# A change to a kernel

A Trainium2 kernel in raw Bass. Each change is traced through the code before it is run; then its result is given, and at the end why.

## The inputs

From the reference program:

~~~python
D_MODEL = 1024
BATCH = 1
SEQ = 256
DEPTH = 1
HEAD_DIM = 64
FOX_HEADS = 8
NSA_HEADS = 8
NSA_GROUPS = 2
NSA_HPG = NSA_HEADS // NSA_GROUPS
BRANCH_WIDTH = 512
N_BRANCH = 2
N_NSA_BRANCH = 3
ROPE_DIM = HEAD_DIM // 4
ROPE_THETA = 500000.0
Q_BLOCK = 128
CMP_LEN = 32
CMP_STRIDE = 16
CMP_HIDDEN = 2 * HEAD_DIM
SLC_LEN = 64
SLC_TOP = 16
WINDOW = 512
FORGET_BIAS_INIT = 4.0
FORCED_SCORE = 1e9
NEG_INF = -1e30
PEER_HEADS = 8
N_KEYS = 128
N_EXPERTS = N_KEYS * N_KEYS
PEER_QDIM = 256
PEER_TOPK = 16
PEER_CHUNK = 128
RMS_EPS = 1e-6
KV_WIDTH = NSA_GROUPS * HEAD_DIM
IN_SPLITS = (BRANCH_WIDTH, BRANCH_WIDTH, BRANCH_WIDTH, FOX_HEADS, BRANCH_WIDTH,
             KV_WIDTH, KV_WIDTH, KV_WIDTH, KV_WIDTH, KV_WIDTH, KV_WIDTH,
             NSA_HEADS * N_NSA_BRANCH, N_BRANCH * D_MODEL)
D_IN = sum(IN_SPLITS)
DELTA_HEAD_DIM = 128
DELTA_WIDTH = D_MODEL // 2
N_DELTA_HEADS = DELTA_WIDTH // DELTA_HEAD_DIM
SHORT_CONV = 5
CHUNK = 64
POOL_WINDOWS = (2, 4, 8, 16)
def setup_inputs(seed=0):
    out = dict(first_inputs(seed))
    for name, value in second_inputs(seed + 1).items():
        if name != "x":
            out[name + "_2"] = value
    return out
def setup_inputs(seed=0):
    import zlib
    import numpy as np
    out = dict(_drawn_inputs(seed))
    spreads = {}
    factors = {'norm_mix': 4.918,
     'fox_f_bias': 16.986,
     'nsa_cmp_pos': 7.747,
     'norm_ffn': 17.191,
     'norm_mix_w_2': 3.113,
     'head_norm_w_2': 5.809,
     'pool_scale_2': 4.03,
     'norm_ffn_w_2': 4.252,
     'norm_final_w_2': 8.081}
    for name, (base, spread) in spreads.items():
        noise = np.random.default_rng([zlib.crc32(name.encode()), seed]).standard_normal(out[name].shape)
        drawn = base * np.exp(spread * noise) if base else spread * noise
        out[name] = __import__('jax').numpy.asarray(drawn.astype(out[name].dtype))
    for name, factor in factors.items():
        out[name] = (out[name] * factor).astype(out[name].dtype)
    return out
~~~

## The kernel

This version passes the check below. Parts that the changes do not touch are left out, as marked.

~~~python
import concourse.bass as bass
from concourse import mybir
from contextlib import ExitStack
F32 = mybir.dt.float32
F32R = mybir.dt.float32r
U32 = mybir.dt.uint32
ALU = mybir.AluOpType
ACT = mybir.ActivationFunctionType
AX = mybir.AxisListType
P = 128
D = 1024
KB = D // P
S = 256
NT = S // P
HW = 1024
PW = 2048
BANK = 512
# ... lines 18 to 20 left out
TOPK = 16
NKEYS = 128
NEXP, CAP = 16, 32
EPS = 1e-6
# ... lines 25 to 28 left out
    def __init__(self, eng, sem, n=0):
        self.eng, self.sem, self.n = eng, sem, n
# ... lines 31 to 58 left out
def build_kernel(nc, A, out):
    ctx = ExitStack()
    with ctx:
        def sb(stack, name, shape, dt=F32):
            return stack.enter_context(nc.sbuf_tensor(name, shape, dt))
        stage_sems = []
        def lasting_sem(name):
            return ctx.enter_context(nc.semaphore(name))
        def sem(name):
            stage_sems.append(nc.alloc_semaphore(name))
            return stage_sems[-1]
# ... lines 70 to 74 left out
        ident = sb(ctx, "ident", [P, P])
# ... lines 76 to 78 left out
        ps = ctx.enter_context(nc.psum_tensor("ps", [P, 8, BANK], F32))
# ... lines 80 to 91 left out
        def link(eng, name, s):
            old = links.get(name)
            links[name] = Link(eng, s, old.n if old else 0)
            return links[name]
        class T:
            pass
        T.nc, T.A, T.ctx, T.sb, T.sem, T.link, T.ps = nc, A, ctx, sb, sem, link, ps
        T.chain_act, T.chain_dve = chain_act, chain_dve
        T.ident, T.h, T.gains, T.ss = ident, h, gains, ss
# ... lines 101 to 110 left out
        with nc.Block() as block:
# ... lines 112 to 117 left out
            def _(act):
                act.dma_start(gains[:, :, :], A["gains"]).then_inc(consts_loaded, 16)
                act.dma_start(ident[:, :], A["ident"]).then_inc(consts_loaded, 16)
# ... lines 121 to 138 left out
def front(T, name, gain, ring, g0, groups, small, refill, xs=None, late_gates=None):
    nc, ps, hT, h, ss = T.nc, T.ps, T.hT, T.h, T.ss
    sem = T.sem
    squares_done, mean_done, root_done, scaled = (sem(f"{name}_{s}") for s in ("squares", "mean", "root", "scaled"))
# ... lines 143 to 151 left out
    def pieces_of(eng, body):
        done = 0
# ... lines 154 to 167 left out
    with nc.Block() as block:
# ... lines 169 to 172 left out
        def _(act):
# ... lines 174 to 176 left out
            nc.scalar.activation(ss[:, 2:4], ss[:, 2:4], ACT.Sqrt).then_inc(root_done, 1)
# ... lines 178 to 185 left out
            for b in range(TB):
                act.wait_ge(bank_ready, b + 1)
                for kk in range(2):
                    k = 2 * b + kk
                    nc.scalar.activation(hT[:, k, :], ps[:, b, kk * S:(kk + 1) * S], ACT.Copy,
                                         scale=T.gains[:, gain, k:k + 1]).then_inc(bank_free, 1)
# ... lines 192 to 214 left out
        def _(dve):
            link = T.link(dve, "dve", T.chain_dve)
            dve.wait_ge(squares_done, NT)
            nc.vector.tensor_scalar(ss[:, 2:4], ss[:, 0:2], 1.0 / D, EPS, ALU.mult, ALU.add).then_inc(mean_done, 1)
# ... lines 219 to 226 left out
            if n_split:
                split_low(0, 0)
                split_low(1, 0)
                for b in range(TB):
                    dve.wait_ge(h_high, b + 1)
                    two = slice(2 * b, 2 * b + 2)
# ... lines 233 to 298 left out
def mixer1(T):
    nc, A, ps, sem = T.nc, T.A, T.ps, T.sem
    stack = ExitStack()
    sb = lambda name, shape: T.sb(stack, name, shape)
    h, hT, ident, ring = T.h, T.hT, T.ident, T.ring1
# ... lines 304 to 326 left out
    def small(pe, done):
# ... lines 328 to 334 left out
        last.then_inc(done, 1)
    gate_high, gate_low, gate_done, gate_kept = [sem(f"merge_{n}") for n in ("high", "low", "done", "kept")]
# ... lines 337 to 377 left out
    def gate_keep(act, pair):
        act.wait_ge(gate_done, 2 * pair + 2)
        at = MERGE + 2 * pair
        nc.scalar.activation(proj[:, at:at + 2, :].rearrange("p b s -> p (b s)"), ps[:, 7, :], ACT.Copy).then_inc(gate_kept, 1)
    def gate_keep_late(dve, pair):
        dve.wait_ge(gate_done, 2 * pair + 2)
        at = MERGE + 2 * pair
        nc.vector.tensor_copy(proj[:, at:at + 2, :].rearrange("p b s -> p (b s)"), ps[:, 7, :]).then_inc(gate_kept, 1)
    with nc.Block() as block:
# ... lines 387 to 454 left out
        def _(act):
# ... lines 456 to 461 left out
            nc.scalar.activation(ft[:, 2, :], ft[:, 2, :], ACT.Ln, bias=1.0).then_inc(fe_ready, 1)
# ... lines 463 to 477 left out
        def _(dve):
            link = T.link(dve, "dve", T.chain_dve)
            nc.vector.memset(kb[:, :, :, NCMP:], 0.0).then_inc(kb_ready, 1)
            for j in range(2):
                tok = proj[:, KC + j, :].rearrange("p (a b) -> p a b", b=16)
                for lh in range(2):
                    nc.vector.tensor_tensor(
# ... lines 485 to 487 left out
                        ALU.add).then_inc(kb_ready, 1)
            nc.vector.tensor_scalar(ft[:, 0, :], ps[:, 4, 0:S], fbias[:, 0:1], None, ALU.add).then_inc(fz_ready, 1)
# ... lines 490 to 520 left out
FOX, CMP, SLC, WIN = range(4)
def attention(T, stack, proj, vtok, gates, clog, kcmp, vcmp, causal, mask_cmp, sel8,
              gate_split_high, gate_split_low, gate_unit, gate_keep, gate_keep_late):
    nc, A, ps, sem = T.nc, T.A, T.ps, T.sem
# ... lines 525 to 544 left out
    with nc.Block() as block:
# ... lines 546 to 554 left out
        def _(pe):
# ... lines 556 to 558 left out
            def score(n):
# ... lines 560 to 564 left out
                for hp in range(2):
                    pair = 2 * hg + hp
# ... lines 567 to 592 left out
            def values(n):
# ... lines 594 to 597 left out
                done = sum(1 for u in units[:n] if u[2] in (FOX, WIN))
                if first and done:
                    pe.wait_ge(out_sb, done)
# ... lines 601 to 614 left out
        def _(dve):
            link = T.link(dve, "dve", T.chain_dve)
            def mask_max(n):
# ... lines 618 to 627 left out
                nc.vector.tensor_tensor(quad(x), sc(n)[:, :, :, 0:w],
                                        m.unsqueeze(1).unsqueeze(1).broadcast_to([P, 2, 2, w]), ALU.add).then_inc(masked, 1)
# ... lines 630 to 632 left out
            def normalise(n):
# ... lines 634 to 645 left out
                nc.vector.tensor_tensor(x, x, stat[:, n % LB, 3, :].unsqueeze(2).broadcast_to([P, 4, w]), ALU.mult).then_inc(p_ready, 1)
# ... lines 647 to 690 left out
def merge_and_peer(T):
    nc, A, ps, sem, ring = T.nc, T.A, T.ps, T.sem, T.ring1
    h, hT, ident = T.h, T.hT, T.ident
# ... lines 694 to 706 left out
    DIAGS, WQ = 8, 2 * HEADS
# ... lines 708 to 711 left out
    diag = carve(DIAGS, P)
# ... lines 713 to 715 left out
    ab, abf, i12 = carve(2, TOPK).bitcast(U32), carve(2, TOPK), carve(2, TOPK)
# ... lines 717 to 746 left out
    uses, turn, before = {}, [], []
# ... lines 748 to 759 left out
    dot_done, gelu_done, coef_ready, diag_ready, slot_free, peer_res = (sem(n) for n in (
# ... lines 761 to 774 left out
    f_high, f_low0, f_low, f_done, f_kept = (sem(f"mix2_{n}") for n in ("high", "first_low", "low", "done", "kept"))
# ... lines 776 to 781 left out
    with nc.Block() as block:
# ... lines 783 to 836 left out
        def _(pe):
# ... lines 838 to 916 left out
            def picks(j):
                for n in range(G * j, G * j + G):
                    t, first, last_pick = n // (PICKS // NT), n % (PICKS // NT) == 0, (n + 1) % (PICKS // NT) == 0
                    pe.wait_ge(diag_ready, n + 1)
# ... lines 921 to 1003 left out
        def _(act):
# ... lines 1005 to 1007 left out
            nc.scalar.activation(ssq[:, 12:13], ident[:, 0:1], ACT.Sqrt)
            def squares(t, b):
                act.wait_ge(res_done, 2 * t + b + 1)
                cols = slice(b * BANK, (b + 1) * BANK)
                nc.scalar.activation(xs[:, t, cols], h[:, t, cols], ACT.Square,
                                     accum_out=ssq[:, 2 * t + b:2 * t + b + 1]).then_inc(squares_done, 1)
            def root(t):
                act.wait_ge(mean_done, t + 1)
                nc.scalar.activation(ssq[:, 8 + t:9 + t], ssq[:, 6 + t:7 + t], ACT.Sqrt).then_inc(root_done, 1)
            def evacuate(t):
                act.wait_ge(bank_ready, 2 * t + 1)
                for k in range(4):
                    nc.scalar.activation(hT[:, k, tok(t)], ps[:, 2 * t, k * P:(k + 1) * P], ACT.Copy,
                                         scale=T.gains[:, 1, k:k + 1]).then_inc(h_act, 1)
# ... lines 1022 to 1051 left out
            def weights(u):
                act.wait_ge(max_ready, u + 1)
                nc.scalar.activation(expw[:, u % 3, :], top[:, u % 2, :], ACT.Exp, bias=low_max[:, u % 3, 0:1],
                                     accum_out=expsum[:, u % 3, 0:1]).then_inc(exp_done, 1)
            def second_root(t):
                act.wait_ge(fin_mean, t + 1)
                nc.scalar.activation(fss[:, t, 6:8], fss[:, t, 4:6], ACT.Sqrt).then_inc(fin_root, 1)
            def second_evacuate(t):
                act.wait_ge(fin_bank, 2 * t + 1)
                for k in range(4):
                    nc.scalar.activation(hT[:, k, tok(t)], ps[:, 4 * t, k * P:(k + 1) * P], ACT.Copy,
                                         scale=T.gains[:, 2, k:k + 1]).then_inc(fin_act, 1)
            def second_high(t):
                for b in range(2):
                    act.wait_ge((fin_act, fin_dve)[b], 4 * (t + 1))
                    four = slice(4 * b, 4 * b + 4)
# ... lines 1068 to 1073 left out
            def coefficients(i):
                j, n0, size = groups[i]
                u, some = n0 // TOPK, slice(n0 % TOPK, n0 % TOPK + size)
# ... lines 1077 to 1079 left out
                for n in range(n0, n0 + size):
                    if n >= DIAGS:
                        act.wait_ge(slot_free, n - DIAGS + 1)
                    nc.scalar.activation(diag[:, n % DIAGS, :], ident[:, :], ACT.Copy,
                                         scale=coef[:, u % 2, n % TOPK:n % TOPK + 1]).then_inc(diag_ready, 1)
            squares(0, 0)
            squares(0, 1)
            root(0)
# ... lines 1088 to 1094 left out
            squares(1, 0)
            coefficients(0)
            squares(1, 1)
            split_high(4)
            coefficients(1)
            root(1)
# ... lines 1101 to 1159 left out
            for b in range(2):
                cols = slice(b * BANK, (b + 1) * BANK)
# ... lines 1162 to 1170 left out
            nc.scalar.activation(h[:, 1, :], gained[1], ACT.Copy, scale=fss[:, 1, 8:9]).then_inc(fin_row, 1)
# ... lines 1172 to 1179 left out
        def _(dve):
            link = T.link(dve, "dve", T.chain_dve)
            for c in range(4):
# ... lines 1183 to 1189 left out
                nc.vector.tensor_tensor(merged[:, 2 * c:2 * c + 2, :].rearrange("p b s -> p (b s)"),
                                        mt[:, c % 2, 0, :], mt[:, c % 2, 1, :], ALU.add).then_inc(merge_ready, 1)
            def residual(t, b):
# ... lines 1193 to 1196 left out
                x = h[:, t, b * BANK:(b + 1) * BANK]
                nc.vector.tensor_tensor(x, x, ps[:, 4 + 2 * t + b, :], ALU.add).then_inc(res_done, 1)
            def mean(t):
                dve.wait_ge(squares_done, 2 * t + 1)
                link(nc.vector.tensor_scalar(ssq[:, 4 + t:5 + t], ssq[:, 2 * t:2 * t + 1], 1.0 / D, EPS, ALU.mult, ALU.add))
                dve.wait_ge(squares_done, 2 * t + 2)
                nc.vector.scalar_tensor_tensor(ssq[:, 6 + t:7 + t], ssq[:, 2 * t + 1:2 * t + 2], 1.0 / D, ssq[:, 4 + t:5 + t],
                                               ALU.mult, ALU.add).then_inc(mean_done, 1)
            def scale(t):
                dve.wait_ge(root_done, t + 1)
                link(nc.vector.reciprocal(ssq[:, 10 + t:11 + t], ssq[:, 8 + t:9 + t]))
                for b in range(2):
                    cols = slice(b * BANK, (b + 1) * BANK)
# ... lines 1210 to 1244 left out
            def pairs(u):
# ... lines 1246 to 1248 left out
                link(nc.vector.tensor_tensor(cand[:, :, :], v16[:, 0, :].unsqueeze(2).broadcast_to([P, TOPK, TOPK]),
                                             v16[:, 1, :].unsqueeze(1).broadcast_to([P, TOPK, TOPK]), ALU.add))
                flat = cand[:, :, :].rearrange("p i j -> p (i j)")
                link(nc.vector.max(top[:, u % 2, 0:8], flat))
                nc.vector.max_index(place[:, 0:8], top[:, u % 2, 0:8], flat)
                link(nc.vector.match_replace(work2[:, :], top[:, u % 2, 0:8], flat, -3e38))
            def places(u):
# ... lines 1256 to 1258 left out
                nc.vector.tensor_scalar(ab[:, 0, :], place[:, :], 4, None, ALU.logical_shift_right)
                link(nc.vector.tensor_scalar(ab[:, 1, :], place[:, :], 15, None, ALU.bitwise_and))
                link(nc.vector.tensor_copy(abf[:, :, :], ab[:, :, :]))
            def experts_of(u):
                full = [P, 2, TOPK, TOPK]
                link(nc.vector.tensor_tensor(eq[:, :, :, :], abf[:, :, :].unsqueeze(3).broadcast_to(full),
                                             iota16[:, :].unsqueeze(1).unsqueeze(1).broadcast_to(full), ALU.is_equal))
                link(nc.vector.tensor_tensor(eq[:, :, :, :], eq[:, :, :, :], i16f[:, :, :].unsqueeze(2).broadcast_to(full), ALU.mult))
                link(nc.vector.reduce_sum(i12[:, :, :], eq[:, :, :, :], AX.X))
                nc.vector.scalar_tensor_tensor(idx[:, u % 3, :], i12[:, 0, :], float(NKEYS), i12[:, 1, :],
                                               ALU.mult, ALU.add).then_inc(idx_ready, 1)
            def dots(i):
                j, n0, size = groups[i]
                for n in range(n0, n0 + size):
                    u, k = n // TOPK, n % TOPK
                    dve.wait_ge(landed[place_of(n)], 16 * turn[n])
                    nc.vector.tensor_tensor_reduce(slot(n)[:, 0:D], slot(n)[:, 0:D], xrow(j // (QUADS // NT)), 1.0, 0.0,
                                                   ALU.mult, ALU.add, act_in[:, u % 2, k:k + 1]).then_inc(dot_done, 1)
            def weigh(i):
                j, n0, size = groups[i]
                u, some = n0 // TOPK, slice(n0 % TOPK, n0 % TOPK + size)
                if n0 % TOPK == 0:
                    dve.wait_ge(exp_done, u + 1)
                    link(nc.vector.reciprocal(inv[:, u % 2, 0:1], expsum[:, u % 3, 0:1]))
# ... lines 1283 to 1285 left out
            def second_scale(t):
                dve.wait_ge(fin_root, t + 1)
                nc.vector.reciprocal(fss[:, t, 8:10], fss[:, t, 6:8]).then_inc(fin_inv, 1)
                dve.wait_ge(fin_inv, t + 1)
                for b in range(2):
                    cols = slice(b * BANK, (b + 1) * BANK)
# ... lines 1292 to 1297 left out
            def second_low(t):
                for b in range(2):
                    dve.wait_ge(fin_high, 2 * t + b + 1)
                    four = slice(4 * b, 4 * b + 4)
# ... lines 1302 to 1311 left out
            scale(0)
# ... lines 1313 to 1330 left out
            scale(1)
# ... lines 1332 to 1340 left out
            for j in range(1, QUADS):
                for n, i in enumerate(of_quad(j)):
# ... lines 1343 to 1350 left out
                    if n == 0 and j == QUADS // NT + 1:
                        dve.wait_ge(slot_free, FIRST)
                        nc.vector.tensor_tensor(h[:, 0, :], h[:, 0, :], ps[:, 4:6, :].rearrange("p b d -> p (b d)"), ALU.add).then_inc(fin_h, 1)
# ... lines 1354 to 1357 left out
                    if n == 0 and j == QUADS // NT + 4:
                        dve.wait_ge(fin_sq, 2)
                        nc.vector.tensor_scalar(fss[:, 0, 2:3], fss[:, 0, 1:2], 1.0 / D, None, ALU.mult).then_inc(fin_part, 1)
                        link(nc.vector.tensor_scalar(fss[:, 0, 4:5], fss[:, 0, 0:1], 1.0 / D, EPS, ALU.mult, ALU.add))
                        dve.wait_ge(fin_part, 1)
                        nc.vector.scalar_tensor_tensor(fss[:, 0, 5:6], fss[:, 0, 4:5], EPS, fss[:, 0, 2:3], ALU.mult, ALU.add).then_inc(fin_mean, 1)
# ... lines 1364 to 1376 left out
            for b in range(2):
                cols = slice(b * BANK, (b + 1) * BANK)
# ... lines 1379 to 1382 left out
                nc.vector.tensor_tensor(h[:, 1, cols], h[:, 1, cols], ps[:, 6 + b, :], ALU.add).then_inc(fin_h, 1)
# ... lines 1384 to 1387 left out
            right = slice(BANK, D)
            link(nc.vector.tensor_tensor_reduce(xs2[1][:, 0:BANK], gained[1][:, right], gained[1][:, right], 1.0, 0.0,
                                                ALU.mult, ALU.add, fss[:, 1, 3:4]))
            link(nc.vector.tensor_scalar(fss[:, 1, 2:3], fss[:, 1, 2:3], 1.0 / D, None, ALU.mult))
            link(nc.vector.tensor_scalar(fss[:, 1, 0:1], fss[:, 1, 0:1], 1.0 / D, EPS, ALU.mult, ALU.add))
            dve.wait_ge(fin_sq, 5)
            link(nc.vector.scalar_tensor_tensor(fss[:, 1, 4:5], fss[:, 1, 1:2], 1.0 / D, fss[:, 1, 0:1], ALU.mult, ALU.add))
            link(nc.vector.scalar_tensor_tensor(fss[:, 1, 2:3], fss[:, 1, 4:5], EPS, fss[:, 1, 2:3], ALU.mult, ALU.add))
            nc.vector.scalar_tensor_tensor(fss[:, 1, 5:6], fss[:, 1, 3:4], 1.0 / D, fss[:, 1, 2:3], ALU.mult, ALU.add).then_inc(fin_mean, 1)
# ... lines 1397 to 1403 left out
class ExpertRing:
# ... lines 1405 to 1412 left out
    def arrived(self, eng, i, pair=0):
        eng.wait_ge(self.loaded[i % RING3], 16 * (i // RING3 + 1) + pair * (16 * PAIR // RING3))
DHEADS, DK, CH = 4, 128, 64
# ... lines 1416 to 1420 left out
def second_block(T):
    nc, A, ps, sem = T.nc, T.A, T.ps, T.sem
    h, hT, ident = T.h, T.hT, T.ident
# ... lines 1424 to 1427 left out
    sb = lambda name, *shape: T.sb(stack, name, [P, *shape])
    utok, pool_m, qkv, z = T.utok, T.pool_m, T.qkv, T.z
    more = Carve(high[:, 8192:])
    vT = more(DHEADS, S)
    more(NT, D)
    dp = more(4, S)
    more(DHEADS, S)
    oT = more(KB, S)
    masks = sb("masks", 2, LEVELS, CH)
    inc, inc_own, decay_mask, eye_own = sb("inc", 2, P), sb("inc_own", 2, CH), sb("decay_mask", 2, CH), sb("eye_own", CH)
    same_chunk = sb("same_chunk", P)
    ones = sb("ones", P)
    conv_w, ab_w = T.conv_w, T.ab_w
    pool_w = sb("pool_w", 4, P)
    pool_scale = sb("pool_scale", 4)
    head_norm = sb("head_norm", 1)
    a_log = sb("a_log", 8)
    dt_bias = sb("dt_bias", 8)
    tok2 = sb("tok2", 2, NT, DHEADS, P)
    loads = [(pool_m, "pool_m"), (masks[:, :, :, :], "masks"), (inc[:, :, :], "inc"), (inc_own[:, :, :], "inc_own"),
             (decay_mask[:, :, :], "decay_mask"), (eye_own[:, :], "eye_own"), (same_chunk[:, :], "same_chunk"), (ones[:, :], "ones"),
             (pool_w[:, :, :], "pool_w"),
             (pool_scale[:, :], "pool_scale"), (head_norm[:, :], "head_norm"), (a_log[:, :], "a_log"),
             (dt_bias[:, :], "dt_bias")]
    c2 = sem("second_consts")
# ... lines 1453 to 1468 stand in the diff
        def _(sync):
            for dst, name in loads:
                sync.dma_start(dst, A[name]).then_inc(c2, 16)
        @block.scalar
        def _(act):
            link = T.link(act, "act", T.chain_act)
            for b in range(12):
                nc.scalar.activation(part(b // 4)[:, b % 4, :], qkv[:, b, :], ACT.Copy, scale=conv_w[:, b, 2:3]).then_inc(centre, 1)
            act.wait_ge(ab_ps, 1)
            ab = ps[:, 4, 0:32].rearrange("p (t d c h) -> p t d c h", t=NT, d=2, c=2)
            nc.scalar.activation(abr[:, 0, :, :, :], ab[:, :, :, 0, :], ACT.Copy).then_inc(a_in, 1)
            nc.scalar.activation(beta, ab[:, :, :, 1, :], ACT.Sigmoid).then_inc(ab_in, 1)
            for i in range(2):
                act.wait_ge(conv_done, i + 1)
                nc.scalar.activation(part(i), part(i), ACT.Silu).then_inc(silu_done, 1)
# ... lines 1484 to 1494 stand in the diff
            act.wait_ge(c2, 16 * len(loads))
            link(nc.scalar.activation(abr[:, 1, :, :, :], abr[:, 0, :, :, :], ACT.Abs))
            link(nc.scalar.activation(abr[:, 1, :, :, :], abr[:, 1, :, :, :], ACT.Exp, scale=-1.0))
            nc.scalar.activation(a_log[:, :], a_log[:, :], ACT.Exp).then_inc(al_exp, 1)
            nc.scalar.activation(abr[:, 1, :, :, :], abr[:, 1, :, :, :], ACT.Ln, bias=1.0).then_inc(g_exp, 1)
            for b in range(2):
                act.wait_ge(kv_ps, b + 1)
                nc.scalar.activation(tok2[:, 0, b, :, :], ps[:, 4 + b, :].rearrange("p (h d) -> p h d", h=DHEADS), ACT.Copy)
            act.wait_ge(pool_ps, 4)
            nc.scalar.activation(dp[:, :, :].rearrange("p g s -> p (g s)"), ps[:, 0:2, :].rearrange("p b c -> p (b c)"),
                                 ACT.Copy).then_inc(pool_sb, 1)
            act.wait_ge(conv_done, 3)
            nc.scalar.activation(part(2), part(2), ACT.Silu).then_inc(v_silu, 1)
            act.wait_ge(pool2_ps, 1)
            for i in range(4):
                nc.scalar.activation(oT[:, 4 + i, :], ps[:, 2 + i // 2, (i % 2) * S:(i % 2 + 1) * S], ACT.Copy, scale=pool_scale[:, i:i + 1])
        @block.vector
        def _(dve):
            link = T.link(dve, "dve", T.chain_dve)
            def convolve(i, blocks, done):
                for tap in (0, 1, 3, 4):
                    off = tap - 2
                    lo, hi = max(0, -off), min(S, S - off)
                    for b in blocks:
                        y = part(i)[:, b % 4, lo:hi]
                        last = nc.vector.scalar_tensor_tensor(y, qkv[:, b, lo + off:hi + off], conv_w[:, b, tap:tap + 1], y,
                                                              ALU.mult, ALU.add)
                    if tap < 4 or not done:
# ... lines 1523 to 1530 stand in the diff
            dve.wait_ge(a_in, 1)
            dve.wait_ge(c2, 16 * len(loads))
            dtb = dt_bias[:, :].rearrange("p (d h) -> p d h", d=2).unsqueeze(1).broadcast_to([P, NT, 2, DHEADS])
            nc.vector.tensor_tensor(abr[:, 0, :, :, :], abr[:, 0, :, :, :], dtb, ALU.add).then_inc(g_in, 1)
            flat = qkT.rearrange("p c h s -> p (c h) s")
# ... lines 1536 to 1551 stand in the diff
            link(nc.vector.scalar_tensor_tensor(abr[:, 2, :, :, :], abr[:, 0, :, :, :], 0.0, abr[:, 1, :, :, :], ALU.max, ALU.add))
            dve.wait_ge(al_exp, 1)
            alb = a_log[:, :].rearrange("p (d h) -> p d h", d=2).unsqueeze(1).broadcast_to([P, NT, 2, DHEADS])
            nc.vector.scalar_tensor_tensor(g_, abr[:, 2, :, :, :], -1.0, alb, ALU.mult, ALU.mult)
            for b in range(2):
                dve.wait_ge(kv_ps, 3 + b)
                nc.vector.tensor_copy(tok2[:, 1, b, :, :], ps[:, 6 + b, :].rearrange("p (h d) -> p h d", h=DHEADS))
        @block.tensor
        def _(pe):
            for t in range(NT):
                for k in range(KB):
                    last = nc.tensor.matmul(ps[:, 4, t * 16:(t + 1) * 16], hT[:, k, t * P:(t + 1) * P], ab_w[:, k, :],
                                            start=(k == 0), stop=(k == KB - 1))
            last.then_inc(ab_ps, 1)
            def token_input(n, t):
                w = ring.piece(8 + n).rearrange("p (k c) -> p k c", k=KB)
                for k in range(KB):
                    last = nc.tensor.matmul(ps[:, 2 + n, t * S:(t + 1) * S], hT[:, k, t * P:(t + 1) * P], w[:, k, :],
# ... lines 1570 to 1590 stand in the diff
                                            pool_m[:, t, i, :], start=(t == 0), stop=(t == NT - 1))
                last.then_inc(pool_ps, 1)
            pe.wait_ge(ab_in, 1)
            pe.wait_ge(kv_ready, 4)
            for b in range(2):
                for hd in range(DHEADS):
                    last = nc.tensor.transpose(ps[:, 4 + b, hd * P:(hd + 1) * P], qkT[:, 1, hd, b * P:(b + 1) * P], ident[:, :])
                last.then_inc(kv_ps, 1)
            pe.wait_ge(pool_sb, 1)
            for i in range(4):
                last = nc.tensor.matmul(ps[:, 2 + i // 2, (i % 2) * S:(i % 2 + 1) * S], pool_w[:, i, :], dp[:, i, :], start=True, stop=True)
            last.then_inc(pool2_ps, 1)
            pe.wait_ge(v_silu, 1)
            for b in range(2):
                for hd in range(DHEADS):
                    last = nc.tensor.transpose(ps[:, 6 + b, hd * P:(hd + 1) * P], vT[:, hd, b * P:(b + 1) * P], ident[:, :])
                last.then_inc(kv_ps, 1)
    delta(T, stack, z, oT, masks, inc, inc_own, decay_mask, eye_own, same_chunk, ones, head_norm, tok2, qkT, beta, g_)
def delta(T, stack, z, oT, masks, inc, inc_own, decay_mask, eye_own, same_chunk, ones, head_norm, tok2, qkT, beta, g_):
    nc, A, ps, sem = T.nc, T.A, T.ps, T.sem
    h, ident, ring = T.h, T.ident, T.ring2
    low_c = Carve(T.low[:, :])
    high_c = Carve(T.arena[:, RING2 * PW:])
    kb_, vb, kdec, qdec = (low_c(NU, P) for _ in range(4))
# ... lines 1615 to 1626 left out
    halves = [slice(0, CH), slice(CH, P)]
# ... lines 1628 to 1633 left out
    with nc.Block() as block:
        @block.vector
        def _(dve):
            link = T.link(dve, "dve", T.chain_dve)
            full = [P, NT, DHEADS, CH]
            for d in range(2):
                nc.vector.tensor_tensor(g_src[:, d, :, :, :], g_[:, :, d, :].unsqueeze(3).broadcast_to(full),
                                        inc_own[:, d, :].unsqueeze(1).unsqueeze(1).broadcast_to(full), ALU.mult).then_inc(src_ready, 1)
# ... lines 1642 to 1644 left out
            for d in range(2):
                nc.vector.tensor_tensor(b_src[:, d, :, :, :], beta[:, :, d, :].unsqueeze(3).broadcast_to(full),
                                        eye_own[:, :].unsqueeze(1).unsqueeze(1).broadcast_to(full), ALU.mult).then_inc(src_ready, 1)
            cum = scal[:, 0, :].rearrange("p (t d h) -> p t d h", t=NT, d=2)
            for d in range(2):
                dve.wait_ge(row_ps, d + 1)
                link(nc.vector.tensor_tensor(qkm[:, d, :, :, :], ps[:, 4 + d, :].rearrange("p (t h c) -> p t h c", t=NT, h=DHEADS),
                                             cum[:, :, d, :].unsqueeze(3).broadcast_to(full), ALU.subtract))
                rows = qkm[:, d, :, :, :].rearrange("p t h c -> p (t h) c")
                nc.vector.scalar_tensor_tensor(rows, rows, 0.0, decay_mask[:, d, :].unsqueeze(1).broadcast_to([P, NT * DHEADS, CH]),
                                               ALU.min, ALU.add).then_inc(d2_in, 1)
# ... lines 1656 to 1668 left out
        def _(pool):
# ... lines 1670 to 1676 left out
            for b in range(4):
                rows = eg[:, :, b % 2, b // 2, :].rearrange("p c (h s) -> p h c s", h=DHEADS)
                cols = slice((b // 2) * P, (b // 2 + 1) * P)
# ... lines 1680 to 1694 left out
        def _(pe):
# ... lines 1696 to 1703 left out
            for d in range(2):
                for ch, rows in enumerate(halves):
                    nc.tensor.matmul(ps[:, 2 * ch + d, :], ones[rows, :], side(g_src, d)[rows], start=True, stop=True).then_inc(row_ps, 1)
# ... lines 1707 to 1711 left out
            for t in range(NT):
                for hd in range(DHEADS):
                    for ch, rows in enumerate(halves):
                        cols = slice(t * P + ch * CH, t * P + (ch + 1) * CH)
# ... lines 1716 to 1725 left out
    with nc.Block() as block:
        @block.gpsimd
        def _(pool):
            for n in range(STEPS):
# ... lines 1730 to 1734 left out
                nc.gpsimd.tensor_tensor(alt(n), own(at, b), masks[:, b % 2, lev, :].unsqueeze(1).broadcast_to([P, 4, CH]),
                                        ALU.mult).then_inc(alt_ready, 1)
                if 12 <= n < 16:
                    g = n - 12
                    nc.gpsimd.tensor_tensor(grp(kdec, g), tok2[:, 0, g // 2, :, :],
                                            scal[:, 2, 4 * g:4 * g + 4].unsqueeze(2).broadcast_to([P, 4, P]), ALU.mult)
# ... lines 1741 to 1786 left out
        def _(dve):
            eye = eye_own[:, :].unsqueeze(1).broadcast_to([P, 4, CH])
            for n in range(STEPS):
# ... lines 1790 to 1801 left out
                if 8 <= n < 16:
                    g = n % 4
                    dst, src, by = ((kb_, tok2[:, 0], scal[:, 3, :]), (vb, tok2[:, 1], all_units(beta)))[n // 4 - 2]
                    nc.vector.tensor_tensor(grp(dst, g), src[:, g // 2, :, :],
                                            by[:, 4 * g:4 * g + 4].unsqueeze(2).broadcast_to([P, 4, P]), ALU.mult)
# ... lines 1807 to 1817 left out
    def place(st, d):
        c = st if d == 0 else 3 - st
        t, lo = c // 2, CH * (c % 2)
        return c, (2 * t + d) * 4, slice(lo, lo + CH), t, c % 2
    with nc.Block() as block:
        @block.tensor
        def _(pe):
# ... lines 1825 to 1869 left out
            for hd in range(DHEADS):
                for t in range(NT):
                    last = nc.tensor.matmul(ps[:, 0, hd * NT + t:hd * NT + t + 1], od[:, 1, hd, t * P:(t + 1) * P], ones[:, 0:1],
                                            start=True, stop=True)
            last.then_inc(on_ps, 1)
            for b in range(2):
                pe.wait_ge(on_diag, b + 1)
                nc.tensor.matmul(ps[:, 2 + b, :], ones[:, :], odiag[:, 4 * b:4 * b + 4, :].rearrange("p a c -> p (a c)"),
                                 start=True, stop=True).then_inc(on_bc, 1)
        @block.vector
        def _(dve):
# ... lines 1881 to 1885 left out
            for st in range(4):
# ... lines 1887 to 1894 left out
                for n, d, c, u0, cols, t, half in both:
# ... lines 1896 to 1900 left out
                    else:
                        dve.wait_ge(s_sb, n - 1)
                        dve.wait_ge(o_ps, n + 1)
                        for q in range(4):
                            last = nc.vector.scalar_tensor_tensor(state[:, d, q, :], state[:, d, q, :], egl[:, t, d, half, q:q + 1],
                                                                  bank4(6 + d)[:, q, :], ALU.mult, ALU.add)
# ... lines 1907 to 1909 left out
            link(nc.vector.tensor_tensor(o, o, sqd, ALU.add))
            nc.vector.tensor_tensor(sqd, o, o, ALU.mult).then_inc(on_sq, 1)
            dve.wait_ge(on_ps, 1)
            nc.vector.tensor_scalar(orn[:, :], ps[:, 0, 0:8], 1.0 / DK, EPS, ALU.mult, ALU.add).then_inc(on_ms, 1)
            link(nc.vector.scalar_tensor_tensor(o, o, head_norm[:, 0:1], z[:, :, :], ALU.mult, ALU.mult))
            dve.wait_ge(on_rt, 1)
            link(nc.vector.reciprocal(orn[:, :], orn[:, :]))
            for b in range(2):
                nc.vector.tensor_tensor(odiag[:, 4 * b:4 * b + 4, :], ident[:, :].unsqueeze(1).broadcast_to([P, 4, P]),
                                        orn[:, 4 * b:4 * b + 4].unsqueeze(2).broadcast_to([P, 4, P]), ALU.mult).then_inc(on_diag, 1)
# ... lines 1920 to 1924 left out
        def _(act):
# ... lines 1926 to 1935 left out
            nc.scalar.activation(orn[:, :], orn[:, :], ACT.Sqrt).then_inc(on_rt, 1)
    res2 = sem("res2")
    with nc.Block() as block:
# ... lines 1939 to 1954 left out
        def _(dve):
            for c in range(4):
                dve.wait_ge(ring.used, G2_OUT + c + 1)
                x = h[:, :, 256 * c:256 * (c + 1)]
                nc.vector.tensor_tensor(x, x, ps[:, c, :].rearrange("p (t c) -> p t c", t=NT), ALU.add).then_inc(res2, 1)
    stack.close()
    experts(T)
def experts(T):
    nc, A, ps, sem = T.nc, T.A, T.ps, T.sem
    h, hT, ident, ring = T.h, T.hT, T.ident, T.expert_ring
    expert_stack = ExitStack()
    low2 = T.sb(expert_stack, "low2", [P, 3 * PW])
    low_c, over_xs, over_hT = Carve(low2), Carve(low2), Carve(hT[:, :, :].rearrange("p k s -> p (k s)"))
    xs = low_c(NT, D)
    xg = low_c(KB, NEXP * CAP)
# ... lines 1970 to 1972 left out
    yb, sg, hh = over_xs(D), over_xs(BANK), over_xs(BANK)
    hidT = over_hT(4, P)
    stack = ExitStack()
    sb = lambda name, *shape: T.sb(stack, name, [P, *shape])
    router_w, ones, iota_s, tokid = sb("router_w", KB, NEXP), sb("ones2", P), sb("iota_s", S), sb("tokid", NT)
# ... lines 1978 to 1981 left out
    diag = T.sb(stack, "diag", [NEXP, NEXP, CAP])
# ... lines 1983 to 1985 left out
    loads = [(router_w[:, :, :], "router_w"), (ones[:, :], "ones"), (iota_s[:, :], "iota_s"), (tokid[:, :], "tokid")]
# ... lines 1987 to 1992 left out
    def small(pe, done):
# ... lines 1994 to 1998 left out
        last.then_inc(done, 1)
    front(T, "ec", 3, T.ring2, G2_EXP, [], small, refill, xs=xs)
    ex_sub, ex_exp, ex_p, pt_ps, pt_sb, rep_ready, cols_ps, bc_ps, oh_ready, xg_ps, xg_sb = (sem(f"ec_{n}") for n in (
        "sub", "exp", "p", "pt_ps", "pt_sb", "rep", "cols_ps", "bc_ps", "oh", "xg_ps", "xg_sb"))
    xe_ready, xs_high, xs_low = sem("ec_xe"), sem("ec_xs_high"), sem("ec_xs_low")
    with nc.Block() as block:
        @block.vector
        def _(dve):
# ... lines 2007 to 2009 left out
            nc.vector.tensor_tensor(probs[:, :, :], lgt, st[:, 0, :].unsqueeze(2).broadcast_to([P, NT, NEXP]), ALU.subtract).then_inc(ex_sub, 1)
            dve.wait_ge(ex_exp, 1)
            link(nc.vector.reduce_sum(st[:, 1, :], probs[:, :, :], AX.X))
            link(nc.vector.reciprocal(st[:, 2, :], st[:, 1, :]))
            nc.vector.tensor_tensor(probs[:, :, :], probs[:, :, :], st[:, 2, :].unsqueeze(2).broadcast_to([P, NT, NEXP]), ALU.mult).then_inc(ex_p, 1)
# ... lines 2015 to 2017 left out
            for r in range(CAP // 8):
                eight = slice(8 * r, 8 * r + 8)
                cur, nxt = pT[:, r % 2, :], pT[:, 1 - r % 2, :]
                link(nc.vector.max(gate[:, eight], cur))
                link(nc.vector.max_index(place[:, eight], gate[:, eight], cur))
                if r < CAP // 8 - 1:
                    link(nc.vector.match_replace(nxt, gate[:, eight], cur, -1.0))
            link(nc.vector.tensor_copy(place_f[:, :], place[:, :]))
            nc.vector.tensor_copy(rep[:, 0, :, :], place_f[:, :].unsqueeze(1).broadcast_to([NEXP, 4, CAP]))
            nc.vector.tensor_copy(rep[:, 1, :, :], gate[:, :].unsqueeze(1).broadcast_to([NEXP, 4, CAP]))
            nc.vector.tensor_tensor(diag[:, :, :], place_f[:, :].unsqueeze(1).broadcast_to([NEXP, NEXP, CAP]),
                                    ident[0:NEXP, 0:NEXP].unsqueeze(2).broadcast_to([NEXP, NEXP, CAP]), ALU.mult).then_inc(rep_ready, 1)
            dve.wait_ge(cols_ps, 1)
            nc.vector.tensor_copy(cols[:, :, :], ps[:, 6, 0:2 * NEXP].rearrange("p (a e) -> p a e", a=2))
            dve.wait_ge(bc_ps, 1)
# ... lines 2033 to 2037 left out
        def _(act):
# ... lines 2039 to 2041 left out
            for k in range(KB):
                act.wait_ge(xg_ps, k + 1)
                nc.scalar.activation(xg[:, k, :], ps[:, k % 4, :], ACT.Copy, scale=T.gains[:, 3, k:k + 1]).then_inc(xg_sb, 1)
# ... lines 2045 to 2049 left out
        def _(pe):
            pe.wait_ge(ex_p, 1)
            for t in range(NT):
                last = nc.tensor.transpose(ps[0:NEXP, 5, t * P:(t + 1) * P], probs[:, t, :], ident[:, :])
            last.then_inc(pt_ps, 1)
            pe.wait_ge(rep_ready, 1)
            for a in range(2):
                last = nc.tensor.transpose(ps[:, 6, a * NEXP:(a + 1) * NEXP], rep[:, a, :, :].rearrange("p c s -> p (c s)"), ident[0:NEXP, 0:NEXP])
            last.then_inc(cols_ps, 1)
            nc.tensor.matmul(ps[:, 7, :], ones[0:NEXP, :], diag[:, :, :].rearrange("p e s -> p (e s)"), start=True, stop=True).then_inc(bc_ps, 1)
# ... lines 2060 to 2078 left out
    with nc.Block() as block:
        @block.sync
        def _(sync):
            def load(q, pair):
                r = q % PER
                e = pair * 2 + q // PER
                sync.wait_ge(ring.used, pair * PAIR + (q - RING3 + 1))
# ... lines 2086 to 2143 left out
        def _(act):
            with act.Fori(0, NEXP) as e:
# ... lines 2146 to 2149 left out
                for half in range(2):
                    act.wait_ge(ring.used, used(2 * KB + 4 * (half + 1), e))
                    nc.scalar.activation(yb[:, half * BANK:(half + 1) * BANK], ps[:, 6 + half, :], ACT.Copy).then_inc(y_ready, 1)
# ... lines 2153 to 2161 left out
            nc.scalar.activation(ss[:, 2:4], ss[:, 2:4], ACT.Sqrt).then_inc(o_root, 1)
            act.wait_ge(o_gained, 2)
            act.wait_ge(o_recip, 1)
            nc.scalar.activation(h[:, 1, :], gained, ACT.Copy, scale=ss[:, 3:4]).then_inc(o_normed[1], 1)
        @block.vector
        def _(dve):
# ... lines 2168 to 2179 left out
            for half in range(2):
                for t in range(NT):
                    cols_h = slice(half * BANK, (half + 1) * BANK)
                    dve.wait_ge(out_ps, 2 * half + t + 1)
                    nc.vector.tensor_tensor(h[:, t, cols_h], h[:, t, cols_h], ps[:, 2 * t + half, :], ALU.add).then_inc(h_ready, 1)
            dve.wait_ge(o_squares, 4)
            link(nc.vector.tensor_tensor(ss[:, 0:2], ssq[:, 0:2], ssq[:, 2:4], ALU.add))
            nc.vector.tensor_scalar(ss[:, 2:4], ss[:, 0:2], 1.0 / D, EPS, ALU.mult, ALU.add).then_inc(o_mean, 1)
            dve.wait_ge(o_root, 1)
            nc.vector.reciprocal(ss[:, 2:4], ss[:, 2:4]).then_inc(o_recip, 1)
# ... lines 2190 to 2201 left out
def host_arrays(inputs):
# ... lines 2203 to 2273 left out
    for lev in range(LEVELS):
        b = 1 << lev
        pair = i[:, None] // (2 * b) == i[None, :] // (2 * b)
# ... lines 2277 to 2333 left out
~~~

## The check

Each version is built for the chip and then run in the instruction-level simulator with its race detector on. The run must end, and the outputs must be finite and agree with the reference within bounds. A version can fail by a data race, a semaphore race, a deadlock, NaN or inf, wrong values, a read of memory that it has not written, or a refusal by the build. The simulator fills memory that was never written with NaN and refuses most reads of bytes that still belong to an earlier tile.

## Change 1, to the kernel above

~~~diff
--- before.py
+++ after.py
@@ -1453,16 +1453,17 @@
     T.low = T.sb(stack, "low", [P, 4 * PW])
     low_c = Carve(T.low)
     sq = low_c(8, S)
-    rs = low_c(4, BANK)
-    eps_c = sb("eps_c", 2)
+    diag = low_c(16, P)
+    rs = sb("rs", 16)
     qk_high = Carve(high)
     qk_high(6144)
     qkT = qk_high(2, DHEADS, S)
     part = lambda i: (qkT[:, i, :, :], qkT[:, i, :, :], vT[:, :, :])[i] if i < 2 else vT[:, :, :]
     abr = sb("abr", 6, NT, 2, DHEADS)
     beta, g_ = abr[:, 4, :, :, :], abr[:, 5, :, :, :]
-    centre, conv_done, silu_done, sq_ready, ss_ps, root, kv_ready, kv_ps, v_silu, ab_in, eps_set, ab_ps, utok_sb = (sem(f"conv_{n}") for n in (
-        "centre", "done", "silu", "sq", "ss_ps", "root", "ready", "kv_ps", "v_silu", "ab", "eps", "ab_ps", "utok_sb"))
+    centre, conv_done, silu_done, sq_ready, ss_ps, ss_sb, root, diag_ready, bc_ps, kv_ready, kv_ps, v_silu, ab_in, ab_ps, utok_sb = (sem(f"conv_{n}") for n in (
+        "centre", "done", "silu", "sq", "ss_ps", "ss_sb", "root", "diag", "bc_ps", "ready", "kv_ps", "v_silu", "ab",
+        "ab_ps", "utok_sb"))
     pool_ps, pool_sb, pool2_ps, g_in, g_exp, al_exp, a_in = (sem(f"pl_{n}") for n in ("ps", "sb", "ps2", "g_in", "g_exp", "al_exp", "a_in"))
     with nc.Block() as block:
         @block.sync
@@ -1484,11 +1485,9 @@
                 if i == 0:
                     act.wait_ge(ring.used, 9)
                     nc.scalar.activation(utok[:, 0, :, :].rearrange("p t c -> p (t c)"), ps[:, 2, :], ACT.Copy).then_inc(utok_sb, 1)
-            act.wait_ge(eps_set, 2)
-            for j in range(4):
-                act.wait_ge(ss_ps, j + 1)
-                nc.scalar.activation(rs[:, j, :], ps[:, (0, 1, 5, 6)[j], :], ACT.Sqrt, bias=eps_c[:, 1 - j // 2:2 - j // 2],
-                                     scale=(float(DK), 1.0)[j // 2]).then_inc(root, 1)
+            for i in range(2):
+                act.wait_ge(ss_sb, i + 1)
+                nc.scalar.activation(rs[:, 8 * i:8 * i + 8], rs[:, 8 * i:8 * i + 8], ACT.Sqrt, scale=(float(DK), 1.0)[i]).then_inc(root, 1)
             act.wait_ge(ring.used, 10)
             nc.scalar.activation(utok[:, 1, :, :].rearrange("p t c -> p (t c)"), ps[:, 3, :], ACT.Copy).then_inc(utok_sb, 1)
             act.wait_ge(g_in, 1)
@@ -1523,8 +1522,6 @@
                         link(last)
                     else:
                         last.then_inc(conv_done, 1)
-            nc.vector.memset(eps_c[:, 0:1], EPS).then_inc(eps_set, 1)
-            nc.vector.memset(eps_c[:, 1:2], EPS * DK).then_inc(eps_set, 1)
             for i in range(2):
                 dve.wait_ge(centre, 4 * (i + 1))
                 convolve(i, range(4 * i, 4 * i + 4), True)
@@ -1536,16 +1533,22 @@
             for i in range(2):
                 dve.wait_ge(silu_done, i + 1)
                 half = flat[:, 4 * i:4 * i + 4, :]
-                for a in range(2):
-                    pair = slice(4 * i + 2 * a, 4 * i + 2 * a + 2)
-                    nc.vector.tensor_tensor(sq[:, pair, :], flat[:, pair, :], flat[:, pair, :], ALU.mult).then_inc(sq_ready, 1)
+                nc.vector.tensor_tensor(sq[:, 4 * i:4 * i + 4, :], half, half, ALU.mult).then_inc(sq_ready, 1)
             dve.wait_ge(centre, 12)
             convolve(2, (8, 9), False)
-            for j in range(4):
-                dve.wait_ge(root, j + 1)
-                link(nc.vector.reciprocal(rs[:, j, :], rs[:, j, :]))
-                two = flat[:, 2 * j:2 * j + 2, :]
-                nc.vector.tensor_tensor(two, two, rs[:, j, :].rearrange("p (a s) -> p a s", a=2), ALU.mult).then_inc(kv_ready, 1)
+            eight = lambda i: slice(8 * i, 8 * i + 8)
+            for i in range(2):
+                dve.wait_ge(ss_ps, i + 1)
+                nc.vector.tensor_scalar(rs[:, eight(i)], ps[:, (7, 0)[i], eight(i)], EPS, None, ALU.add).then_inc(ss_sb, 1)
+            for i in range(2):
+                dve.wait_ge(root, i + 1)
+                link(nc.vector.reciprocal(rs[:, eight(i)], rs[:, eight(i)]))
+                nc.vector.tensor_tensor(diag[:, eight(i), :], ident[:, :].unsqueeze(1).broadcast_to([P, 8, P]),
+                                        rs[:, eight(i)].unsqueeze(2).broadcast_to([P, 8, P]), ALU.mult).then_inc(diag_ready, 1)
+            for b in range(4):
+                dve.wait_ge(bc_ps, b + 1)
+                two = flat[:, 2 * b:2 * b + 2, :]
+                nc.vector.tensor_tensor(two, two, ps[:, (0, 1, 5, 6)[b], :].rearrange("p (a s) -> p a s", a=2), ALU.mult).then_inc(kv_ready, 1)
             convolve(2, (10, 11), True)
             dve.wait_ge(g_in, 1)
             dve.wait_ge(g_exp, 1)
@@ -1570,21 +1573,30 @@
                                             start=(k == 0), stop=(k == KB - 1))
                 if t == NT - 1:
                     last.then_inc(ring.used, 1)
-            def squares(j):
-                pe.wait_ge(sq_ready, j + 1)
-                nc.tensor.matmul(ps[:, (0, 1, 5, 6)[j], :], ones[:, :], sq[:, 2 * j:2 * j + 2, :].rearrange("p a s -> p (a s)"),
-                                 start=True, stop=True).then_inc(ss_ps, 1)
+            def squares(i):
+                pe.wait_ge(sq_ready, i + 1)
+                for a in range(4 * i, 4 * i + 4):
+                    for t in range(NT):
+                        last = nc.tensor.matmul(ps[:, (7, 0)[i], a * NT + t:a * NT + t + 1], sq[:, a, t * P:(t + 1) * P], ones[:, 0:1],
+                                                start=True, stop=True)
+                last.then_inc(ss_ps, 1)
+            def spread(b):
+                pe.wait_ge(diag_ready, b // 2 + 1)
+                nc.tensor.matmul(ps[:, (0, 1, 5, 6)[b], :], ones[:, :], diag[:, 4 * b:4 * b + 4, :].rearrange("p a c -> p (a c)"),
+                                 start=True, stop=True).then_inc(bc_ps, 1)
             ring.arrived(pe, 8)
             token_input(0, 0)
             token_input(0, 1)
             ring.arrived(pe, 9)
             token_input(1, 0)
             pe.wait_ge(c2, 16 * len(loads))
-            for j in range(4):
-                squares(j)
+            squares(0)
+            squares(1)
             token_input(1, 1)
+            for b in range(4):
+                spread(b)
             pe.wait_ge(utok_sb, 2)
-            pe.wait_ge(root, 4)
+            pe.wait_ge(kv_ready, 2)
             for i in range(4):
                 for t in range(NT):
                     last = nc.tensor.matmul(ps[:, i // 2, (i % 2) * S:(i % 2 + 1) * S], utok[:, i // 2, t, (i % 2) * P:(i % 2 + 1) * P],
~~~

### Trace

1. The diff, hunk by hunk.
 - Names: `rs` leaves the low carve (4×512) and becomes `sb("rs", 16)`. `diag = low_c(16, P)` takes its carve place, and `eps_c` and `eps_set` go. New semaphores are `ss_sb`, `diag_ready`, `bc_ps`.
 - Scalar: four full-bank Sqrts out of PSUM become two in-place Sqrts on `rs[:, 8i:8i+8]`.
 - Vector: two memsets go. `sq_ready` rises once per half. Then come adds of EPS out of banks 7 and 0, reciprocals, diagonals, and multiplies by banks 0, 1, 5, 6.
 - Tensor: `squares(i)` makes column sums in banks 7 and 0, `spread(b)` fills banks 0, 1, 5, 6, and the wait `root, 4` becomes `kv_ready, 2`.

2. Names and space. The unpack has 15 targets (`centre` to `utok_sb`). The strings are centre, done, silu, sq, ss_ps, ss_sb, root, diag, bc_ps, ready, kv_ps, v_silu, ab, ab_ps, utok_sb: also 15, in matching order. In the carve, `sq` holds 8·256 = 2048 words and `diag` 16·128 = 2048, the same 4096 of 8192 as before. `rs` needs 64 bytes against 8 for `eps_c`. No printed line still uses `eps_c` or `eps_set`.

3. Column indices of `squares`. For i = 0, a runs 0..3 and t 0..1, so `a * NT + t` covers 0..7 in bank 7. For i = 1, a runs 4..7 and covers 8..15 in bank 0. The vector engine reads `ps[:, (7, 0)[i], eight(i)]`, which is bank 7 columns 0..7 and bank 0 columns 8..15. Every column read was written. The matmul has stationary `sq[:, a, t*P:(t+1)*P]` and moving `ones[:, 0:1]`, giving out[token, 0] = the sum over the head dimension. `delta` holds the same operand form. Each matmul starts and stops its own column; the Trainium skill's PSUM page says a starting matmul clears bits over the bank, not data, and nothing accumulates afterwards. `ones` is covered by `pe.wait_ge(c2, 16 * len(loads))` just before.

4. Values. Before: i = 0 gave sqrt(64·ss + 64·EPS), since j = 0, 1 picked `eps_c[:, 1:2]`. Now it is sqrt(64·(ss + EPS)). For i = 1 both forms are sqrt(ss + EPS). `diag[p, idx, c]` is rs[p, idx] where p = c and 0 elsewhere, so `ones` transposed times it gives rs[c, idx] on every row. For b = 3 the indices are 12..15, that is a = 6, 7 with t = 0, 1. The view "(a s)" puts a_local·256 + t·128 + c in that place, and `two` is blocks 6 and 7. Every entry stays finite because EPS is inside the root, so no zero meets an infinity.

5. Is `sq` complete when `squares(0)` begins? One instruction now writes `sq[:, 0:4, :]` and raises `sq_ready` to 1; the second raises it to 2. `squares(1)` waits for 2. The counts agree.

6. Chain through `rs`. The vector add writes rs[0:8] after `ss_ps` ≥ 1, `ss_sb` becomes 1, the scalar engine takes the root in place, `root` becomes 1, and the vector engine waits for it. The reciprocal is wrapped in `link` before the diagonal reads it. The second half uses 8..15, with values 2 throughout, so no bytes overlap. The scalar engine's rise to `root` = 2 follows `ss_sb` ≥ 2.

7. Bank 0 is used three times: does `spread(0)` overwrite columns 8..15 before the second add has read them? `spread(0)` waits only for `diag_ready` ≥ 1, and `root` ≥ 1 derives from the first add alone. On the vector queue, however, both adds precede the first reciprocal and first diagonal. The Trainium skill's tensor page calls the vector queue strict FIFO, which by itself speaks of issue. As for completion, the kernel's own `link(nc.vector.tensor_scalar(ab[:, 1, :], ...))` covers the unlinked write to `ab[:, 0, :]` before `abf` is copied, so a later completion is taken there to cover an earlier instruction. Here the linked reciprocal and then the diagonal's increment both come after the second add. The read of bank 0 is therefore finished at `diag_ready` = 1.

8. Collisions elsewhere. While the vector engine reads bank 7, the tensor engine writes bank 0 (`squares(1)`) or bank 3 (`token_input(1, 1)`). While it reads bank 0 for the second add, the tensor engine is in bank 3 or stands at `diag_ready`. `spread(1)` writes bank 1 while the multiply for b = 0 reads bank 0, and each multiply waits `bc_ps` ≥ b + 1. The scalar engine meanwhile reads banks 2 and 3 behind `ring.used` 9 and 10. Bank 4 belongs to `ab`, untouched.

9. The removed `root, 4` wait held the pool matmuls off banks 0 and 1 until the scalar engine had read them. The readers are now the multiplies for b = 0 and 1, which raise `kv_ready` to 1 and 2; `pe.wait_ge(kv_ready, 2)` fits. Transposes into banks 4 and 5 wait `kv_ready, 4`, after the b = 2 read of bank 5. The later transposes into 6 and 7 come after that wait too, so the b = 3 read and the add from bank 7 are over. Some of the lines that use bank 7 before this block are left out; they belong to earlier blocks.

10. `spread` input: b = 0, 1 read diag entries 0..7 behind `diag_ready` 1, and b = 2, 3 read 8..15 behind 2. `ident` was loaded long before, and both inputs of the diagonal product start at partition 0.

11. In-place multiply of `two`: its last earlier writer is the Silu, behind `silu_done`, and its earlier reader is the vector engine's own square, covered by `sq_ready`, which `squares` waits for, and then by the vector engine's waits for `ss_ps`. The key transposes wait for all four multiplies. No unordered access appears.

12. Can the engines stall each other? Vector needs `ss_ps` 2; tensor reaches it after `token_input(1, 0)`, `c2`, and `sq_ready` 2, which vector issued earlier behind `silu_done` 2. Scalar reaches that Silu after `ring.used` 9, raised by `token_input(0, 1)`, before `squares`. Scalar's wait for `ring.used` 10 needs `token_input(1, 1)`, which stands right after `squares(1)` and before any spread. Spreads need `diag_ready`, which needs `root`, raised by scalar before its wait for 10. `utok_sb` 2 follows. `g_in` was raised by vector before the squares. `v_silu` needs `conv_done` 3, from `convolve(2, (10, 11), True)` after the multiplies. No cycle.

13. Operand rules: the multiply takes one input from PSUM and one from SBUF, the add takes one PSUM input, matmul outputs are 512 or 1 fp32 columns inside one bank, and Sqrt uses an immediate scale.

14. Weighing: no fault was found. The riskiest access is `spread(0)` writing bank 0 after the second add has read it, closed by the vector queue placing that add before the linked reciprocal and the increment of `diag_ready`. The remaining doubt lies in unseen uses of names and bank 7. The forecast is that the version should pass.

Verdict before the run: it passes the check (chance of passing: 88 in 100).

### Result

The version passed the check. It also gave the right result on a Trainium2 chip.

## Why change 1 passed

A near version failed with a data race:

~~~text
PsumBankConflict: PSUM bank conflict (core 0): DVE READ(ps) and the earlier PE WRITE(ps) both use PSUM bank 7, partitions 0-31, and nothing orders them: the earlier instruction is PE instruction #2929 and engine DVE is only synchronized with PE instructions through #2921.
Prior Instruction I-8112 :  PE Matmult out=[dt.float32@ps_set+3599:[[4096, 128], [1, 1]]] in=[dt.float32@ones_set:[[128, 128], [1, 1]], dt.float32@low_set+1920:[[8192, 128], [1, 128]]] start_tensor_calc=True stop_tensor_calc=True tile_size=(128, 128) tile_position=(0, 0)  update:S[conv_ss_ps]++1
[cut]
~~~

From that version to this one:

~~~diff
--- before.py
+++ after.py
@@ -1540,5 +1540,5 @@
             for i in range(2):
                 dve.wait_ge(ss_ps, i + 1)
-                nc.vector.tensor_scalar(rs[:, eight(i)], ps[:, 7, eight(i)], EPS, None, ALU.add).then_inc(ss_sb, 1)
+                nc.vector.tensor_scalar(rs[:, eight(i)], ps[:, (7, 0)[i], eight(i)], EPS, None, ALU.add).then_inc(ss_sb, 1)
             for i in range(2):
                 dve.wait_ge(root, i + 1)
@@ -1578,5 +1578,5 @@
                 for a in range(4 * i, 4 * i + 4):
                     for t in range(NT):
-                        last = nc.tensor.matmul(ps[:, 7, a * NT + t:a * NT + t + 1], sq[:, a, t * P:(t + 1) * P], ones[:, 0:1],
+                        last = nc.tensor.matmul(ps[:, (7, 0)[i], a * NT + t:a * NT + t + 1], sq[:, a, t * P:(t + 1) * P], ones[:, 0:1],
                                                 start=True, stop=True)
                 last.then_inc(ss_ps, 1)
~~~

The place most easily broken is the hand-over of the column sums. After `squares(0)` raises `ss_ps` to 1, the vector engine may read `eight(0)` while the tensor engine runs `squares(1)`, and nothing orders those two. `ps[:, (7, 0)[i], ...]`, in both the matmul and `tensor_scalar`, puts the halves in banks 7 and 0, so the first read and the second half's writes share no bank.

The near version used bank 7 for both. Its message fits: offset 3599 is 7·512 + 15, column 15 of bank 7, and `low_set+1920` is `sq` block 7, second half, so the write is the last matmul of `squares(1)`. The reader is synchronized only through #2921, eight PE instructions before #2929, which is the end of `squares(0)`. So the reader is likely the first add, of columns 0 to 7. Disjoint columns do not help: the deciding rule, in the message and on the Trainium skill's PSUM page, goes by bank and 32-partition quadrant.

Bank 0 is then reused by `spread(0)`. It waits on `diag_ready`, which the vector engine raises only after the second add and a linked reciprocal.

The trace in hindsight. The forecast was right. Step 8 decided it: while the vector engine reads bank 7, the tensor engine writes bank 0 or 3, so the conflict that the near version had in bank 7 is absent. Step 14 ranked the reuse of bank 0 as riskiest instead; no run shown tests that pair failing.

Step 4 is false in "sqrt(64·ss + 64·EPS)" and "sqrt(64·(ss + EPS))": `DK` is 128, so both are sqrt(128·(ss + EPS)). The old and new forms still agree.

Step 7 rested partly on `link`, whose class is mostly left out, step 9 on unseen earlier uses of bank 7, and step 10 on the unseen wait for `ident`. The pass settles these for the simulator; the chip run shows a right result there.

To carry over. When a producer is split into halves so that a reader can start on the first, check that the second half's PSUM writes go to another bank than that read, since disjoint columns of one bank and the same partitions still conflict.
